# A change to a kernel

A Trainium2 kernel in Tile. Each change is traced through the code before it is run; then its result is given, and at the end why.

## The inputs

From the reference program:

~~~python
D_MODEL = 1024
BATCH = 1
SEQ = 1024
DEPTH = 2
HEAD_DIM = 64
ATTN_HEADS = 8
ATTN_KV_HEADS = 2
ATTN_GROUP = ATTN_HEADS // ATTN_KV_HEADS
WINDOW = 128
ATTN_BLOCK = 128
ROPE_THETA = 10000.0
RET_HEADS = 4
RET_DK = 64
RET_DV = 64
RET_CHUNK = 128
GLA_HEADS = 4
GLA_DK = 32
GLA_DV = 64
GLA_CHUNK = 64
GLA_GATE_RANK = 16
GLA_GATE_NORMALIZER = 16.0
EPS = 1e-6
ATTN_W = ATTN_HEADS * HEAD_DIM
RET_W = RET_HEADS * RET_DV
GLA_W = GLA_HEADS * GLA_DV
D_MIX = ATTN_W + RET_W + GLA_W
IN_SIZES = (
    ATTN_HEADS * HEAD_DIM, ATTN_KV_HEADS * HEAD_DIM, ATTN_KV_HEADS * HEAD_DIM, ATTN_W,
    RET_HEADS * RET_DK, RET_HEADS * RET_DK, RET_HEADS * RET_DV, RET_W,
    GLA_HEADS * GLA_DK, GLA_HEADS * GLA_DK, GLA_HEADS * GLA_DV, GLA_W,
    GLA_GATE_RANK,
)
D_IN = sum(IN_SIZES)
IN_SPLITS = [int(s) for s in np.cumsum(IN_SIZES)[:-1]]
kernel_name = "hymba_style_swa_retention_gla_hybrid"
_drawn_inputs = setup_inputs
def setup_inputs(seed: int = 0) -> dict:
    key = jax.random.key(seed)
    ks = jax.random.split(key, 16)
    f32 = jnp.float32
    x = jax.random.normal(ks[0], (BATCH, SEQ, D_MODEL), f32)
    c = jax.random.normal(ks[1], (BATCH, D_MODEL), f32)
    positions = jnp.broadcast_to(jnp.arange(SEQ, dtype=jnp.int32)[None, :], (BATCH, SEQ))
    w_mod = jax.random.normal(ks[2], (DEPTH, D_MODEL, 3 * D_MODEL), f32) * (0.5 * D_MODEL ** -0.5)
    b_mod = jax.random.normal(ks[3], (DEPTH, 3 * D_MODEL), f32) * 0.01
    pre_norm_gain = 1.0 + 0.02 * jax.random.normal(ks[4], (DEPTH, D_MODEL), f32)
    post_norm_gain = 1.0 + 0.02 * jax.random.normal(ks[5], (DEPTH, D_MODEL), f32)
    w_in = jax.random.normal(ks[6], (DEPTH, D_MODEL, D_IN), f32) * (D_MODEL ** -0.5)
    attn_sinks = 0.5 * jax.random.normal(ks[7], (DEPTH, ATTN_HEADS), f32)
    gla_gate_w = jax.random.normal(ks[8], (DEPTH, GLA_GATE_RANK, GLA_HEADS * GLA_DK), f32) * (GLA_GATE_RANK ** -0.5)
    gla_gate_b = 0.01 * jax.random.normal(ks[9], (DEPTH, GLA_HEADS * GLA_DK), f32)
    gla_norm_gain = 1.0 + 0.02 * jax.random.normal(ks[10], (DEPTH, GLA_DV), f32)
    w_out = jax.random.normal(ks[11], (DEPTH, D_MIX, D_MODEL), f32) * (D_MIX ** -0.5)
    return {"x": x, "c": c, "positions": positions, "w_mod": w_mod, "b_mod": b_mod,
            "pre_norm_gain": pre_norm_gain, "post_norm_gain": post_norm_gain, "w_in": w_in,
            "attn_sinks": attn_sinks, "gla_gate_w": gla_gate_w, "gla_gate_b": gla_gate_b,
            "gla_norm_gain": gla_norm_gain, "w_out": w_out}
def setup_inputs(seed=0):
    import zlib
    import numpy as np
    out = dict(_drawn_inputs(seed))
    spreads = {}
    factors = {'b_mod': 2.88,
     'pre_norm_gain': 3.588,
     'post_norm_gain': 6.445,
     'attn_sinks': 22.73,
     'gla_gate_b': 8.0,
     'gla_norm_gain': 8.0}
    for name, (base, spread) in spreads.items():
        noise = np.random.default_rng([zlib.crc32(name.encode()), seed]).standard_normal(out[name].shape)
        drawn = base * np.exp(spread * noise) if base else spread * noise
        out[name] = __import__('jax').numpy.asarray(drawn.astype(out[name].dtype))
    for name, factor in factors.items():
        out[name] = (out[name] * factor).astype(out[name].dtype)
    return out
~~~

## The kernel

This version passes the check below. Parts that the changes do not touch are left out, as marked.

~~~python
import math
from contextlib import ExitStack, contextmanager
import numpy as np
import concourse.bass as bass
import concourse.tile as tile
from concourse import bass_utils, mybir
from concourse._compat import with_exitstack
F32 = mybir.dt.float32
F32R = mybir.dt.float32r
I32 = mybir.dt.int32
AF = mybir.ActivationFunctionType
ALU = mybir.AluOpType
AX = mybir.AxisListType
P = 128
# ... lines 15 to 50 left out
def host_constants():
# ... lines 52 to 72 left out
    c["ones"] = np.ones((P, 4), f)
    r = np.ones((P, 256), f)
# ... lines 75 to 86 left out
    def add(self, name, on, run, after=(), take=(), give=(), rank=None, at=0.0, size=0):
        bias, e = TWEAK.get(str(name), (0.0, None))
        on = {e: on[e]} if e else on
        after = [a if isinstance(a, tuple) and isinstance(a[-1], float) else (a, 0.0) for a in after]
# ... lines 91 to 146 left out
def trunk(ctx: ExitStack, tc: tile.TileContext, ins, cst, out):
# ... lines 148 to 155 left out
    cp = ctx.enter_context(tc.tile_pool(name="const", bufs=1))
    bp = ctx.enter_context(tc.tile_pool(name="big", bufs=1))
    gp = ctx.enter_context(tc.tile_pool(name="work", bufs=2))
    skew(cp, "cpad", CPAD)
    skew(gp, "gpad", GPAD)
    ps = ctx.enter_context(tc.tile_pool(name="psum", bufs=3, space=bass.MemoryType.PSUM))
# ... lines 162 to 204 left out
    def mult(dst, lhsT, rhs, start, stop, cost=None):
        T.matmul(dst, lhsT, rhs, start=start, stop=stop)
        if cost is not None:
            clk[0] += cost
            return
        n = 1
        for d in rhs.shape[1:]:
            n *= d
        c = n / 2400.0
        if rhs.dtype == F32R:
            c = max(c, 0.107 if lhsT.shape[-1] > 64 else 0.055)
        else:
            c = max(4 * c, 0.21 if n > 2 else 0.03)
        clk[0] += c
# ... lines 219 to 293 left out
    ones = cload("ones", eng=A)
    allones = ones[:, 0:1].to_broadcast((P, P))
    pos_i = gp.tile([8, P], I32, tag="t1", name="posi", bufs=B1)
    A.dma_start(pos_i, pos_in.rearrange("o (t p) -> (o t) p", p=P))
    freq = cload("freq", eng=A)
    c_act = cp.tile([P, 8], F32, name="c_act")
    th0 = small(8)
    A.activation(th0, c_nat, AF.Tanh, scale=0.5)
    V.scalar_tensor_tensor(c_act, th0, 1.0, c_nat, ALU.add, ALU.mult)
    V.tensor_scalar(c_act, c_act, 0.5, None, ALU.mult)
    mhalf = cp.tile([P, 8], F32, name="mhalf")
    V.memset(mhalf, -0.5)
    xs = dr.tile([NT, P, D], F32, name="xs")
    mixS = dr.tile([NT, P, 2, KT, P], F32, name="mixS")
    mixF = dr.tile([NT, P, KT, P], F32, name="mixF")
    aoS = dr.tile([NT, P, 4, P], F32, name="aoS")
    sgS = dr.tile([NT, P, 256], F32, name="sgS")
    srS = dr.tile([NT, P, 256], F32, name="srS")
    twS = dr.tile([4, 4, P, 512], F32, name="twS")
    tabS = dr.tile([NP_, P, 2, 256], F32, name="tabS")
    modc = {}
    modg = {}
    def mod_rows(l, j, eng=nc.sync):
        rows = t1()[0:16, 0:P]
        eng.dma_start(rows[0:8, :], b_mod[l:l + 1, j * D:(j + 1) * D].rearrange("o (k p) -> (o k) p", p=P))
        eng.dma_start(rows[8:16, :], pre_g[l:l + 1, :].rearrange("o (k p) -> (o k) p", p=P))
        return rows
    def mod_rows_t(rows, pool=aux):
        pr = pool()
        transp(pr[:, 0:16], rows, ident[0:16, 0:16])
        rc = small(16)
        V.tensor_copy(rc, pr[:, 0:16])
        return rc
    def mod_cols(l, j, hh, pm, rc):
        res = modc[(l, j)]
        ks = slice(4 * hh, 4 * hh + 4)
        if j == 0:
            V.tensor_tensor(res[:, ks], pm[:, 0:4], rc[:, ks], ALU.add)
        else:
            col = small(4)
            V.tensor_tensor(col, pm[:, 0:4], rc[:, ks], ALU.add)
            V.scalar_tensor_tensor(res[:, ks], col, 1.0, rc[:, 8 + 4 * hh:12 + 4 * hh], ALU.add, ALU.mult)
    def mod_tile(l, j):
        modc[(l, j)] = cp.tile([P, KT], F32, name=nm(f"mod{j}"), tag=f"mod{j}")
    rc0 = []
    def mod_third(l, j):
        wv = w_mod[l].rearrange("(p k) n -> p k n", k=KT)
        if j < 2:
            mod_tile(l, j)
            rows = mod_rows(l, j)
            yield lat("mod1", l)
            rc = mod_rows_t(rows)
        else:
            res = cp.tile([P, D], F32, name=nm("modg"), tag="modg")
            modg[l] = res
        wts = []
        def part(hh, k):
            wt = stage()
            c0 = j * D + 512 * hh
            dma("lwm", wt, wv[:, k, c0:c0 + 512])
            return wt
        for hh in range(2):
            c0 = j * D + 512 * hh
            acc = gp.tile([P, 512], F32, tag="acc", name=nm("acc"), bufs=1)
            if j == 2:
                G.memset(acc, 0.0)
                nc.sync.dma_start(acc[0:1, :], b_mod[l:l + 1, c0:c0 + 512])
            for k in range(KT):
                if wts:
                    wt = wts.pop()
                else:
                    wt = part(hh, k)
                    yield lat("mod2", l)
                n = KT * hh + k + 1
                if n < 2 * KT:
                    wts.append(part(n // KT, n % KT))
                if k == 0 and j < 2:
                    V.tensor_scalar(acc, wt, c_act[:, k:k + 1], None, ALU.mult)
                else:
                    V.scalar_tensor_tensor(acc, wt, c_act[:, k:k + 1], acc, ALU.mult, ALU.add)
                if k < KT - 1:
                    yield lat("mod2", l)
            yield lat("mod3", l)
# ... lines 377 to 383 stand in the diff
            else:
                mult(pm, allones, acc, True, True)
                gain = stage()
                nc.sync.dma_start(gain, post_g[l:l + 1, 512 * hh:512 * hh + 512].to_broadcast((P, 512)))
                V.tensor_tensor(res[:, 512 * hh:512 * hh + 512], pm, gain, ALU.mult)
            yield lat("mod5", l)
        flag(("mod", l, j), lat("mod6", l))
    def mod_all(l, js, after=None):
        if after is not None:
            yield (0.0, after)
        else:
            yield L["ms"]
        for j in js:
            yield from mod_third(l, j)
    sincos = cp.tile([P, NT, 2, 64], F32, name="sincos")
    TWO_PI = 2.0 * math.pi
    def cw_consts(scale):
        rest = TWO_PI
        cs = []
        for _ in range(4):
            e = math.floor(math.log2(abs(rest))) if rest else 0
            q = 2.0 ** (e - 10)
            v = math.floor(rest / q) * q
            cs.append(v)
            rest -= v
        return [v * scale for v in cs]
    MAGIC = 1.5 * 2.0 ** 23
    posf = cp.tile([P, 8], F32, name="posf")
    def angle_steps(ang, nn):
        PIF = float(np.nextafter(np.float32(math.pi), np.float32(0)))
        def whole(scale):
            V.tensor_scalar(nn, ang, scale, MAGIC, ALU.mult, ALU.add)
        def turns():
            V.tensor_scalar(nn, nn, MAGIC, None, ALU.subtract)
        def less(cv):
            V.scalar_tensor_tensor(ang, nn, -cv, ang, ALU.mult, ALU.add)
        for n in (4096.0, 1.0):
            yield lambda n=n: whole(1.0 / (TWO_PI * n))
            yield turns
            for cv in cw_consts(n):
                yield lambda cv=cv: less(cv)
        yield lambda: V.tensor_scalar(ang, ang, PIF, -PIF, ALU.min, ALU.max)
    def tables_T():
        for p in range(NP_):
            yield L["tt1"]
            rep_ = t2()
            V.tensor_copy(rep_.rearrange("p (s t h k) -> p s t h k", s=2, t=2, h=4),
                          sincos[:, 2 * p:2 * p + 2, :, 0:32].rearrange("p t s k -> p s t k").unsqueeze(3)
                          .to_broadcast((P, 2, 2, 4, 32)))
            yield L["tt2"]
            pt = aux()
            for i in range(4):
                transp(pt[:, i * P:(i + 1) * P], rep_[:, i * P:(i + 1) * P], ident)
            tb = t2()
            A.activation(tb, pt, AF.Copy, scale=0.125)
            yield from pause("ya")
            nc.sync.dma_start(tabS[p], tb.rearrange("p (s n) -> p s n", s=2))
    gnc = cp.tile([P, DEPTH], F32, name="gnc")
    def unit(l, name):
        at = OUT_AT if name[0] == "o" else TURNED_AT if name in TURNED else PLAIN_AT
        return place(PLACE[l][name], at, 320 if name == ("gg" if l else "rq") else 256)
    queue, flying = [], []
    def convert():
        conv, st = flying.pop(0)
        conv(*st)
    def loader(l):
        while queue or flying:
            if queue:
                n, issue, conv = queue.pop(0)
                while flying and sum(len(s) for _, s in flying) + n > LAG + 1:
                    convert()
                flying.append((conv, issue()))
                yield L["ld1m"] if manual[0] else lat("ld1", l)
            else:
                convert()
                yield L["ld2m"] if manual[0] else lat("ld2", l)
        loading[0] = False
    loading = [False]
    def drain():
        while queue:
# ... lines 464 to 477 left out
    def load(l, name, first=None, kcs=range(KT // 2), later=False):
# ... lines 479 to 492 left out
        def conv(kc, st, sg=None):
# ... lines 494 to 499 left out
            elif first is not None:
# ... lines 501 to 620 left out
    def project(dst, l, t, w, n=256, ks=range(KT)):
        if ks[-1] == KT - 1:
            await_flag(("hT", l, t))
        c = slice((t % 2) * P, (t % 2) * P + P)
# ... lines 625 to 672 left out
    def modulated(l, t, j, x, by, lo_by):
# ... lines 674 to 676 left out
        for k in range(4):
            kt = 4 * j + k
            ks = slice(k * P, (k + 1) * P)
# ... lines 680 to 686 left out
        for i, h_ in enumerate(hf):
            ks = slice(2 * i, 2 * i + 2) if by == "S" else slice(0, 4)
            hv = h_.rearrange("p (k n) -> p k n", k=4)[:, ks]
            ko = slice(4 * j + ks.start, 4 * j + ks.stop)
# ... lines 691 to 751 left out
    for a in ORDER:
# ... lines 753 to 755 left out
        elif a[0] == "q":
# ... lines 757 to 775 left out
    def first_gates():
# ... lines 777 to 818 left out
        def rows_out(i):
            def run(e, u):
                if ("rs", i) not in cell:
                    cell[("rs", i)] = t2()
                c = slice(256 * u, 256 * u + 256)
# ... lines 824 to 826 left out
        def rows_turned(i):
            def run():
                cell[("rt", i)] = aux()
                for b in range(4):
                    bs = slice(b * P, (b + 1) * P)
# ... lines 832 to 837 left out
        def rows_end(i):
            ks, gs = slice(2 * i, 2 * i + 2), slice(8 + 2 * i, 10 + 2 * i)
# ... lines 840 to 872 left out
        def norm(t, after=(), at_=0.0):
# ... lines 874 to 891 left out
        def modulate(p, i):
            ks = slice(2 * i, 2 * i + 2)
            cuts = ((0, P), (P, 2 * P)) if (p, i) == (0, 0) else ((0, 2 * P),)
            def mod(e, c0, c1):
# ... lines 896 to 898 left out
                for u in range(2):
                    kt, c = 2 * i + u, slice(256 * u + c0, 256 * u + c1)
# ... lines 901 to 939 left out
        def gate_product(t, i):
            c = slice((t % 2) * P, (t % 2) * P + P)
# ... lines 942 to 970 left out
                V.tensor_tensor(ga[:, 1], cell[("pm", t)][:, 256:272], f(ga[:, 0]), ALU.subtract)
# ... lines 972 to 1095 left out
        sn, cs = sincos[:, :, 0, :], sincos[:, :, 1, :]
        def sines(e):
            rv = ang[0].rearrange("p (t k) -> p t k", t=NT)
            A.activation(cs, rv, AF.Sin, scale=0.5)
            A.activation(sn, rv, AF.Sin)
        def cosine(e):
            V.scalar_tensor_tensor(cs, cs, -2.0, cs, ALU.mult, ALU.mult)
            V.tensor_scalar(cs, cs, 1.0, None, ALU.add)
# ... lines 1104 to 1106 left out
        def gw_load(l):
            if not gwf:
                gwf.append(t1())
            c = slice(P * l, P * l + P)
# ... lines 1111 to 1153 left out
    stR = cp.tile([P, 2, P], F32, name="stR")
    stG = cp.tile([P, 4, 64], F32, name="stG")
    stC = cp.tile([P, 64], F32, name="stC")
    gz = {}
    def gla_tiles():
        for b in range(2):
# ... lines 1160 to 1164 left out
            else:
                gz["sc"] = [z_[:, 1024 * j:1024 * j + 1024].rearrange("p (c h q) -> p c h q", c=2, h=4)
                            for j in range(2)]
    def rotary(dst, src, nh, t, kind):
        s4 = src.rearrange("p (h c k) -> p h c k", h=nh, c=2)
        sn = sincos[:, t, 0, kind * 32:kind * 32 + 32]
        cs = sincos[:, t, 1, kind * 32:kind * 32 + 32]
# ... lines 1172 to 1174 left out
        V.tensor_tensor(d4, s4, cs.unsqueeze(1).unsqueeze(1).to_broadcast((P, nh, 2, 32)), ALU.mult)
# ... lines 1176 to 1203 left out
    def attn_rot(l, hf, g, w_):
        sn, cs = t2(), t2()
        for s, d in ((0, sn), (1, cs)):
# ... lines 1207 to 1209 left out
        for c in range(2):
            pm = mm()
            project_T(pm, l, hf, w_, c * P)
            V.tensor_tensor(u[c], pm, cs, ALU.mult)
# ... lines 1214 to 1234 left out
    def attn_two(l, ts, g, q):
# ... lines 1236 to 1245 left out
        for t in ts:
            pss[t] = [aux(), aux()]
            n = P if t == 0 else 2 * P
            cols = slice((t + 1) * P - n, (t + 1) * P)
            for j in range(2):
                qc = slice(P * (t % 4), P * (t % 4) + P)
                for i, (a, b) in enumerate(PASSES):
                    for r in range(2):
                        rr = slice(64 * r, 64 * r + 64)
# ... lines 1255 to 1293 left out
        po = aux()
        for i, t in enumerate(ts):
            for q_, (vt, pvv) in enumerate(mv[t]):
                for r in range(2):
                    mult(po[64 * r:64 * r + 64, 256 * i:256 * i + 256].rearrange("p (j n) -> p j n", j=2),
                         vt[:, 64 * r:64 * r + 64], h4(pvv)[:, r:4:2, :], q_ == 0, q_ == len(mv[t]) - 1, 0.215)
        ao = t2()
        copy("aoc", ao, po)
# ... lines 1302 to 1304 left out
    def store_mix(l, ts, kt0, src):
        def cols(d, *i):
            return d[(slice(ts[0], ts[1] + 1), slice(None)) + i].rearrange("t p k q -> p t k q")
        def four(x):
            return x.rearrange("p (t k q) -> p t k q", t=2, k=2)
        if l == DEPTH - 1 and ts[0] >= PLAIN:
            mf = t2()
            copy("mf", mf, src)
            dma("smh", cols(mixF, slice(kt0, kt0 + 2)), four(mf))
# ... lines 1314 to 1316 left out
        dma("smh", cols(mixS, 0, slice(kt0, kt0 + 2)), four(f(mh)))
        dma("sml", cols(mixS, 1, slice(kt0, kt0 + 2)), four(f(ml)))
    def head_norm_gate(l, ts, po, gate, scale, eps, kt0):
# ... lines 1320 to 1322 left out
        A.activation(sq, po, AF.Square)
# ... lines 1324 to 1328 left out
        V.tensor_tensor(heads(g1), heads(po), r.unsqueeze(2).to_broadcast((P, 8, 64)), ALU.mult)
# ... lines 1330 to 1361 left out
        yield lat("gz1", l)
        if t >= 4:
            yield (0.0, ("z", l, 0))
        pt = aux()
        transp(pt[0:48, 0:P], f(ga).rearrange("p a n -> p (a n)"), ident)
        A.activation(gat[l][0:48, (t % 4) * P:(t % 4 + 1) * P], pt[0:48, 0:P], AF.Copy)
        flag(("ga", l, t), lat("gz2", l))
    las = {}
    def gla_z(l, i):
        z = aux()
        mult(z, gwt[:, l, :], gat[l], True, True)
        flag(("z", l, i))
        return z
    def gla_abs(z):
        e, la = t2(), t2()
        A.activation(e, z, AF.Abs)
        V.tensor_scalar(la, z, 0.0, None, ALU.min)
        return e, la
    absz = {}
    def gla_log(l, i):
        if (l, i) not in absz:
            for t in range(4 * i, 4 * i + 4):
                yield (0.0, ("ga", l, t))
            yield (0.0, "gwt")
            absz[(l, i)] = gla_abs(gla_z(l, i))
        e, la = absz[(l, i)]
        A.activation(e, e, AF.Exp, scale=-1.0)
        yield from pause("yt")
        A.activation(e, e, AF.Ln, bias=1.0)
        yield from pause("ya")
        V.tensor_tensor(la, la, e, ALU.subtract)
        V.tensor_scalar(la, la, 1.0 / 16.0, None, ALU.mult)
        las[(l, i)] = la
        flag(("la", l, i), lat("gl1", l))
    dec = {}
    def b32(ap):
        return ap.rearrange("p (b i) -> p b i", i=32)
    def b16(ap):
        return ap.rearrange("p (m i) -> p m i", i=16)
    def cb32(ap):
        return ap.rearrange("p (c b i) -> p c b i", c=2, i=32)
    def gla_decays(l, p):
        yield (0.0, ("la", l, p // 2))
        if p > 0:
            yield (0.0, ("dec0", l, p - 1))
        la = las[(l, p // 2)][:, 256 * (p % 2):256 * (p % 2) + 256]
        lc, bc = t1(), t1()
        dA, dB, dC = t2(), t2(), t2()
        g = gp.tile([P, 2, 25], F32, tag="gs", name=nm("gs"), bufs=2)
        bw = dA[:, 0:256]
        V.tensor_scalar(lc, la, LOG_CLAMP, None, ALU.max)
        G.memset(g, 0.0)
        V.tensor_tensor_scan(bw, rmask, la, 0.0, ALU.mult, ALU.add)
        V.tensor_tensor_scan(bc, rmask, lc, 0.0, ALU.mult, ALU.add)
        ends = b32(bw)[:, :, 31:32]
        V.tensor_tensor(b32(dA[:, 256:512]), ends.to_broadcast((P, 8, 32)), b32(bw), ALU.subtract)
        yield lat("gda", l)
        mid = gp.tile([P, 32], F32, tag="mid", name=nm("mid"), bufs=1)
        V.scalar_tensor_tensor(mid, lc[:, 4::8], 0.5, bc[:, 3::8], ALU.mult, ALU.add)
        V.tensor_tensor(dB[:, 0:256].rearrange("p (b i) -> p b i", i=8), bc.rearrange("p (b i) -> p b i", i=8),
                        mid.unsqueeze(2).to_broadcast((P, 32, 8)), ALU.subtract)
        half = b32(bw)[:, :, 15:16].to_broadcast((P, 8, 16))
        eng("ak0").tensor_tensor(dC[:, 0:128].rearrange("p (m i) -> p m i", i=8),
                                 mid[:, 0::2].unsqueeze(2).to_broadcast((P, 16, 8)), b16(bc)[:, :, 0:8], ALU.subtract)
        eng("ak1").tensor_tensor(b16(dC[:, 128:256]), b32(bw)[:, :, 16:32], half, ALU.subtract)
        eng("ak2").tensor_tensor(b16(dC[:, 256:384]), half, b32(bw)[:, :, 0:16], ALU.subtract)
        eng("ak3").tensor_tensor(b16(dB[:, 256:512]), mid[:, 1::2].unsqueeze(2).to_broadcast((P, 16, 16)), b16(bc),
                                 ALU.subtract)
        yield lat("gdb", l)
        B4 = cb32(bw)[:, :, :, 31]
        V.tensor_copy(g[:, :, 8:19:5], B4[:, :, 1:4])
        V.tensor_tensor(g[:, :, 12:18:5], g[:, :, 8:14:5], B4[:, :, 2:4], ALU.add)
        V.tensor_tensor(g[:, :, 16:17], g[:, :, 12:13], B4[:, :, 3:4], ALU.add)
        for c in range(2):
            V.tensor_tensor_scan(g[:, c, 21:25], ones[:, 0:4], B4[:, c], 0.0, ALU.mult, ALU.add)
        yield lat("gdc", l)
        A.activation(g, g, AF.Exp)
        A.activation(dA, dA, AF.Exp)
        A.activation(dB, dB, AF.Exp)
        A.activation(dC[:, 0:384], dC[:, 0:384], AF.Exp)
# ... lines 1442 to 1447 stand in the diff
            yield (0.0, ("core", l, p - 1))
        dA, dB, dC, g = dec[(l, p)]
        flag(("dec0", l, p))
        kxz, kdz, scz = gz["kx"], gz["kd"], gz["sc"][p % 2]
        q, k = qk[:, 0:256], qk[:, 256:512]
        a1, ad = t2(), t2()
        V.tensor_tensor(a1, qk, dA, ALU.mult)
        V.tensor_tensor(ad, qk, dB, ALU.mult)
        q1, k1 = a1[:, 0:256], a1[:, 256:512]
        yield lat("gca", l)
        eng("kd0").tensor_tensor(b16(kdz[:, 0])[:, :, 0:8], b16(k)[:, :, 0:8],
                                 dC[:, 0:128].rearrange("p (m i) -> p m i", i=8), ALU.mult)
        eng("kd1").tensor_tensor(b32(kdz[:, 1])[:, :, 0:16], b32(k)[:, :, 0:16], b16(dC[:, 256:384]), ALU.mult)
        eng("kd2").tensor_tensor(b16(kdz[:, 2, 0:128]), b32(q)[:, :, 16:32], b16(dC[:, 128:256]), ALU.mult)
        def grown(i, at, src, by):
            d = kxz[:, i].rearrange("p c (b i) -> p c b i", i=32)[:, :, at]
            n = d.shape[2]
            eng(f"kx{i}").tensor_tensor(d, cb32(src)[:, :, at], by.unsqueeze(3).to_broadcast((P, 2, n, 32)), ALU.mult)
        grown(3, slice(0, 4), k1, g[:, :, 16:20])
        grown(2, slice(2, 4), q1, g[:, :, 3:14:10])
        grown(0, slice(0, 2), k1, g[:, :, 8:10])
        copy("kx1", kxz[:, 1].rearrange("p c (b i) -> p c b i", i=32)[:, :, 0:4:2], cb32(k1)[:, :, 0:4:2])
        yield lat("gcb", l)
        qb = t1()
        eng("qb").tensor_tensor(cb32(qb), cb32(q1), g[:, :, 20:24].unsqueeze(3).to_broadcast((P, 2, 4, 32)), ALU.mult)
        yield lat("gc2", l)
        pt = aux()
        for c in range(2):
            transp(pt[:, c * P:(c + 1) * P], kxz[:, 3, c], ident)
        kbn = t1()
        A.activation(kbn, pt[:, 0:256], AF.Copy)
        for c in range(2):
            while opened[0] > 1:
                yield 0.2
            sp = [aux() for _ in range(4)]
            hold[0] = turn_of[0]
            cs, ms = slice(P * c, P * c + P), slice(8 * c, 8 * c + 8)
# ... lines 1485 to 1503 stand in the diff
            for h in range(4):
                d, z_ = sp[h], scz[:, c, h]
                A.activation(z_[0:64, 32:P], d[0:64, 160:256], AF.Copy)
                V.copy_predicated(z_, mask2[:, 0:P], d[:, 0:P])
                copy("gcx", z_[64:96, 96:P], d[64:96, 256:288])
                V.copy_predicated(b32(z_)[:, :, 16:32], mask2[:, P:P + 4].unsqueeze(2).to_broadcast((P, 4, 16)),
                                  b16(d[:, 288:352]))
            yield lat("gc3", l)
        yield lat("gc4", l)
        both_ = aux()
        opened[0] += 1
        for c in range(2):
            t = 2 * p + c
            v = vs[c]
            if c:
                yield lat("gc6", l)
            if t > 0:
# ... lines 1521 to 1530 stand in the diff
                    mult(pst[32 * h:32 * h + 32, 0:64], kbn[:, c * P + 32 * h:c * P + 32 * h + 32],
                         v[:, 64 * h:64 * h + 64], True, True, 0.03)
                V.scalar_tensor_tensor(stC, stC, g[:, c, 24:25], pst[:, 0:64], ALU.mult, ALU.add)
                eng("stx").tensor_tensor(stG, stC.unsqueeze(1).to_broadcast((P, 4, 64)),
                                         hmask.unsqueeze(2).to_broadcast((P, 4, 64)), ALU.mult)
                flag(("stG", l, t + 1), lat("gc5", l))
        opened[0] -= 1
        flag(("core", l, p))
        job(gla_out(l, (2 * p, 2 * p + 1), both_))
    def gla_out(l, ts, po):
        yield from head_norm_gate(l, ts, po, gates_of(sgS, ts, "lsg"), 1.0 / 64.0, EPS, 6)
    def ret_rot(t, src, dec_):
        r = t1()
        rotary(r, src, 4, t, 1)
        eng("rdec").tensor_tensor(h4(r), h4(r), dec_.unsqueeze(2).to_broadcast((P, 4, 64)), ALU.mult)
        return r
    def ret_two(l, ts, qkv):
        yield lat("rc1", l)
        tts = {}
        for t in ts:
            q, k, v = qkv[t]
            pt = aux()
            for j in range(2):
                transp(pt[:, j * P:(j + 1) * P], q[:, j * P:(j + 1) * P], ident)
                transp(pt[:, (2 + j) * P:(3 + j) * P], k[:, j * P:(j + 1) * P], ident)
            tts[t] = t2()
            copy("rT", tts[t], pt)
        yield lat("rc2", l)
        sp = [aux(), aux()]
        for i, t in enumerate(ts):
# ... lines 1561 to 1568 stand in the diff
            for c in range(2):
                V.tensor_tensor(h4(scs[t])[:, c:4:2], sp[c][:, 256 * i:256 * i + 256].rearrange("p (h q) -> p h q", h=2),
                                causal.unsqueeze(1).to_broadcast((P, 2, P)), ALU.mult)
        yield lat("rc3", l)
        both_ = aux()
        opened[0] += 1
        for i, t in enumerate(ts):
            if t > 0:
                yield (0.0, ("stR", l, t))
            _, k, v = qkv[t]
# ... lines 1579 to 1598 stand in the diff
        job(ret_out(l, ts, both_))
    def ret_out(l, ts, po):
        yield from head_norm_gate(l, ts, po, gates_of(srS, ts, "lsr"), 4.0 / 64.0, 4.0 * EPS, 4)
    def y_half(l, t, nh, mixt, ss, yg):
        pm = mm()
        w0, w1 = used(l, f"o{2 * nh}"), used(l, f"o{2 * nh + 1}")
        accum(pm.rearrange("p (s n) -> p s n", s=2),
              lambda a, k: mixt[:, a, k, :], lambda b, k: both(w0[:, b, k, 0:256], w1[:, b, k, 0:256]))
        A.activation(yg, pm, AF.Square, accum_out=ss[:, nh:nh + 1])
        V.tensor_tensor(yg, pm, modg[l][:, 512 * nh:512 * nh + 512], ALU.mult)
    def y_last(l, mixt, ss, yg):
        s3 = small(3)
        for u in range(2):
            pm = mm()[:, 0:256]
            w = used(l, f"o{2 + u}")
            accum(pm, lambda a, k: mixt[:, a, k, :], lambda b, k: w[:, b, k, 0:256])
            c = slice(256 * u, 256 * u + 256)
            A.activation(yg[:, c], pm, AF.Square, accum_out=s3[:, u:u + 1])
            if u == 0:
                V.tensor_tensor(s3[:, 2:3], ss[:, 0:1], s3[:, 0:1], ALU.add)
                V.tensor_tensor(yg[:, c], pm, modg[l][:, 512 + 256 * u:768 + 256 * u], ALU.mult)
        r = rstd2(s3[:, 1:3])
        V.tensor_tensor(yg[:, c], pm, modg[l][:, 768:1024], ALU.mult)
        return r
    def load_mix(l, t):
        if t < 2:
            await_flag(("s", l, 1, t))
        for k in range(4):
            await_flag(("mix1", l, t, k))
        for kt0 in (4, 6):
            await_flag(("mix", l, t, kt0))
        mixt = mix_tile()
        for a in range(2):
            dma("lmix", f(mixt[:, a]), mixS[t, :, a])
        return mixt
    def finish(l, t, ss, yg, r=None):
        r = rstd2(ss) if r is None else r
        xt = [t2(), t2()]
        for j in range(2):
            sl = slice(512 * j, 512 * j + 512)
            dma("lx", xt[j], x_in[0, t * P:(t + 1) * P, sl] if l == 0 else xs[t, :, sl])
            V.scalar_tensor_tensor(xt[j], yg[j], r, xt[j], ALU.mult, ALU.add)
            dma("sx", out[0, t * P:(t + 1) * P, sl] if l == DEPTH - 1 else xs[t, :, sl], xt[j])
        yield lat("fin1", l)
        if l + 1 < DEPTH:
            yield from pre(l + 1, t, xt)
    def need_mix(l, t):
        for k in range(4):
            await_flag(("mix1", l, t, k))
        for kt0 in (4, 6):
            await_flag(("mix", l, t, kt0))
    def mpart(t, c):
        x = t2()
        dma("lmix", x.rearrange("p (k q) -> p k q", k=4), mixF[t, :, 4 * c:4 * c + 4, :])
        return x
    def slots(b):
        return b[:, :, 0:4, :], b[:, :, 4:8, :]
    class Two:
        def __init__(self, ab):
            self.ab = ab
        def __getitem__(self, i):
            return self.ab[i[1]][i[2] // 2][i[0], i[2] % 2, i[3]]
    def mix_ahead(m):
        l = DEPTH - 1
        for t in range(2):
            for k in range(4):
                yield (0.0, ("mix1", l, t, k))
            for kt0 in (4, 6):
                yield (0.0, ("mix", l, t, kt0))
        yield L["ma"]
        for t in range(2):
            m[t] = load_mix(l, t)
        flag("ahead")
    def last_output(l, ahead):
        gcol = [modg[l][:, 0:512], modg[l][:, 512:1024]]
        def kept():
            return gp.tile([P, 4, 129], F32, tag="smx", name=nm("kept"), bufs=SMB).rearrange("p h q -> p (h q)")[:, 0:512]
        def waste():
            return gp.tile([P, 512], F32, tag="acc", name=nm("sq"), bufs=1)
        def add(dst, bank, s):
            V.tensor_tensor(dst, bank, s, ALU.add)
        yg, ss = {}, {}
        def summed(t, nh, bank, s, c=slice(0, 512), i=None):
# ... lines 1682 to 1688 left out
            def rest():
# ... lines 1690 to 1693 left out
                yield L[("u2h" if c != slice(0, 512) else "u2") + z]
# ... lines 1695 to 1697 left out
        def end(t, n=2):
            z = "z" if n == 3 else "y" if t == NT - 2 else ""
            xt = [t2(), t2()]
            for j in range(2):
                sl = slice(512 * j, 512 * j + 512)
# ... lines 1703 to 1790 left out
        def prod(dst, a, name, start=True, stop=True, c=slice(0, 512)):
# ... lines 1792 to 1829 left out
        for p in range(1, NP_):
# ... lines 1831 to 1876 left out
            h0, h1 = slice(0, 256), slice(256, 512)
# ... lines 1878 to 1888 left out
    def layer(l):
# ... lines 1890 to 1927 left out
        G.memset(stR, 0.0)
# ... lines 1929 to 2004 left out
        def rows(d, hf, *i):
            return d[(slice(4 * hf, 4 * hf + 4), slice(None)) + i].rearrange("t p q -> p t q")
        def gate(g, hf, kk, pm):
# ... lines 2008 to 2021 left out
            ts = ms = slice(0, 4)
            if l == DEPTH - 1:
                t0 = max(PLAIN - 4 * hf, 0)
                if t0 < 4:
                    dma("sm0", rows(mixF, hf, k)[:, t0:4], tiles(ao, slice(t0, 4)))
                ts = slice(0, min(t0 + 1, 4)) if t0 else slice(0, 4, 2)
                ms = slice(0, 2) if few else ts
# ... lines 2029 to 2034 left out
        for hf in range(2):
            for g in range(2):
                attn_rot(l, hf, g, used(l, f"aq{g}"))
                pump()
                if hf:
                    if l == DEPTH - 1 and g == 0:
                        sw_first("W00")
                    elif l == DEPTH - 1:
# ... lines 2043 to 2152 left out
~~~

## The check

Each version is built for the chip and then run in the instruction-level simulator with its race detector on. The run must end, and the outputs must be finite and agree with the reference within bounds. A version can fail by a data race, a semaphore race, a deadlock, NaN or inf, wrong values, a read of memory that it has not written, or a refusal by the build. The simulator fills memory that was never written with NaN and refuses most reads of bytes that still belong to an earlier tile. Tile gives a tile its slot at its first write; tiles of one tag take their slots in the order in which the code first writes them, while other ready work may be reordered; a deadlock over slots is found when the kernel is built. The race detector takes semaphore waits and drains, with what follows from them, as order. Queue order serves between TensorE's matmuls and transposes, except in the row-tile case below; on another engine it does not order a compute instruction's write after an earlier compute instruction's read, whatever the distance. It also counts as data races, when nothing orders them, two engines on one PSUM bank and 32-partition quadrant, reads included; two matmuls from different row tiles of one tiling mode into one bank and quadrant; and two Pool instructions in which different Q7 cores both read or both write the same 16 partitions, the cores being counted from each operand's start partition. A wait on an engine's compute instruction covers its earlier compute instructions. Most reads of SBUF or PSUM bytes last written under another tensor's name are refused, padding included.

## Change 1, to the kernel above

~~~diff
--- before.py
+++ after.py
@@ -377,7 +377,9 @@
             pm = aux()
             if j < 2:
                 for b in range(4):
-                    mult(pm[:, b:b + 1], acc[:, b * P:(b + 1) * P], ones[:, 0:1], True, True)
+                    for u in range(2):
+                        o = slice(64 * u, 64 * u + 64)
+                        mult(pm[o, b:b + 1], acc[:, b * P:(b + 1) * P][:, o], ones[:, 0:1], True, True, 0.105)
                 mod_cols(l, j, hh, pm, rc)
                 if j == 0:
                     flag(("modh", l, hh), lat("mod4", l))
@@ -1442,6 +1444,7 @@
         dec[(l, p)] = (dA, dB, dC, g)
         flag(("dec", l, p), lat("gd3", l))
     QSC = 32.0 ** -0.5
+    TILE = 0.042
     def gla_core(l, p, qk, vs):
         yield (lat("gc1", l), ("dec", l, p))
         if p:
@@ -1485,19 +1488,21 @@
             q8 = b16(ad[:, 0:256])[:, ms]
             for i in range(5):
                 for h in range(4):
-                    r = slice(32 * h, 32 * h + 32)
-                    d = sp[h]
-                    if i == 0:
-                        mult(d[:, 192:256], kxz[r, 0, c], kxz[r, 2, c, 64:128], True, True, 0.061)
-                    elif i == 1:
-                        mult(d[:, 160:352].rearrange("p (b i) -> p b i", i=96)[:, :, 0:32], kxz[r, 1, c],
-                             cb32(q1)[r, c, 1:4:2], True, True, 0.061)
-                    elif i == 2:
-                        mult(d[:, 288:352], kdz[r, 1, cs], kdz[r, 2, 64 * c:64 * c + 64], True, True, 0.061)
-                    else:
-                        mult(b16(d[:, 0:P])[:, :, 8 * (i - 3):8 * (i - 3) + 8],
-                             (kdz[:, 0], ad[:, 256:512])[i - 3][r, cs], q8[r, :, 8 * (i - 3):8 * (i - 3) + 8],
-                             True, True, 0.061)
+                    for u in range(2 if i else 1):
+                        r, o = slice(32 * h, 32 * h + 32), slice(64 * u, 64 * u + 64)
+                        d = sp[h][o]
+                        if i == 0:
+                            mult(d[:, 192:256], kxz[r, 0, c, o], kxz[r, 2, c, 64:128], True, True, TILE)
+                        elif i == 1:
+                            mult(d[:, 160 + 96 * u:192 + 96 * u], kxz[r, 1, c, o], cb32(q1)[r, c, 1 + 2 * u], True, True,
+                                 TILE)
+                        elif i == 2:
+                            mult(d[:, 288 + 32 * u:320 + 32 * u], kdz[r, 1, cs][:, o],
+                                 kdz[r, 2, 64 * c + 32 * u:64 * c + 32 * u + 32], True, True, TILE)
+                        else:
+                            e = slice(8 * (i - 3), 8 * (i - 3) + 8)
+                            mult(b16(d[:, 0:P])[:, 4 * u:4 * u + 4, e], (kdz[:, 0], ad[:, 256:512])[i - 3][r, cs][:, o],
+                                 q8[r, 4 * u:4 * u + 4, e], True, True, TILE)
                 if i == 1 or i == 3:
                     yield lat("gcs", l)
             hold[0] = None
@@ -1521,10 +1526,14 @@
                 yield (0.0, ("stG", l, t))
             po = both_[:, 256 * c:256 * c + 256]
             if t > 0:
-                mult(po, qb[:, c * P:(c + 1) * P], stG.rearrange("p h d -> p (h d)"), True, False)
+                for u in range(2):
+                    o = slice(64 * u, 64 * u + 64)
+                    mult(po[o], qb[:, c * P:(c + 1) * P][:, o], stG.rearrange("p h d -> p (h d)"), True, False, 0.215)
             for h in range(4):
-                mult(po[:, 64 * h:64 * h + 64], scz[:, c, h], v[:, 64 * h:64 * h + 64],
-                     t == 0, t == 0 or h == 3)
+                for u in range(2):
+                    o = slice(64 * u, 64 * u + 64)
+                    mult(po[o, 64 * h:64 * h + 64], scz[:, c, h, o], v[:, 64 * h:64 * h + 64],
+                         t == 0, t == 0 or h == 3, 0.105)
             if t < NT - 1:
                 pst = aux()
                 for h in range(4):
@@ -1561,8 +1570,10 @@
             for h in range(4):
                 r = slice(64 * (h % 2), 64 * (h % 2) + 64)
                 c = (h // 2) * P
-                mult(sp[h % 2][:, 256 * i + c:256 * i + c + P], tts[t][r, 256 + c:256 + c + P], tts[t][r, c:c + P],
-                     True, True)
+                for u in range(2):
+                    o = slice(64 * u, 64 * u + 64)
+                    mult(sp[h % 2][o, 256 * i + c:256 * i + c + P], tts[t][r, 256 + c:256 + c + P][:, o],
+                         tts[t][r, c:c + P], True, True, 0.105)
         scs = {}
         for i, t in enumerate(ts):
             scs[t] = t2()
@@ -1579,20 +1590,25 @@
             qT, sc = tts[t], scs[t]
             po = both_[:, 256 * i:256 * i + 256]
             for j in range(2):
-                if t > 0:
-                    mult(po[:, j * P:(j + 1) * P], qT[:, j * P:(j + 1) * P], stR[:, j, :], True, False)
+                for u in range(2 if t > 0 else 0):
+                    o = slice(64 * u, 64 * u + 64)
+                    mult(po[o, j * P:(j + 1) * P], qT[:, j * P:(j + 1) * P][:, o], stR[:, j, :], True, False, 0.11)
                 for h in (2 * j, 2 * j + 1):
-                    mult(po[:, 64 * h:64 * h + 64], sc[:, h * P:(h + 1) * P], v[:, 64 * h:64 * h + 64],
-                         t == 0, t == 0 or h % 2 == 1)
+                    for u in range(2):
+                        o = slice(64 * u, 64 * u + 64)
+                        mult(po[o, 64 * h:64 * h + 64], sc[:, h * P:(h + 1) * P][:, o], v[:, 64 * h:64 * h + 64],
+                             t == 0, t == 0 or h % 2 == 1, 0.105)
             if t < NT - 1:
                 pst = aux()
-                for j in range(2):
-                    mult(pst[:, j * P:(j + 1) * P], k[:, j * P:(j + 1) * P], v[:, j * P:(j + 1) * P], True, True)
+                for h in range(4):
+                    e = slice(64 * h, 64 * h + 64)
+                    mult(pst[64 * (h % 2):64 * (h % 2) + 64, 64 * (h // 2):64 * (h // 2) + 64], k[:, e], v[:, e], True,
+                         True, 0.06)
                 for c in range(2):
                     r = slice(64 * c, 64 * c + 64)
                     blk = stR[r, :, 64 * c:64 * c + 64]
                     V.tensor_tensor(blk, blk,
-                                    pst[r, 0:256].rearrange("p (j n) -> p j n", j=2)[:, :, 64 * c:64 * c + 64], ALU.add)
+                                    pst[r, 0:P].rearrange("p (j n) -> p j n", j=2), ALU.add)
                 V.tensor_tensor(stR, stR, cdt.unsqueeze(2).to_broadcast((P, 2, P)), ALU.mult)
                 flag(("stR", l, t + 1), lat("rc4", l))
         opened[0] -= 1
~~~

### Trace

1. The diff, hunk by hunk.
- `mod_third`: each column sum into `pm[:, b:b + 1]` becomes two matmuls of 64 output partitions, `pm[o, b:b + 1]`.
- `TILE = 0.042`: a cost constant that feeds only `clk[0]`.
- `gla_core` scores: the five matmul groups into `sp[h]` write only 64-partition halves `sp[h][o]` and, for i=1 to 4, narrower column ranges.
- `gla_core` output: the `qb`·`stG` and `scz`·`v` matmuls into `po` are split by `u`.
- `ret_two` scores: matmuls into `sp[h % 2]` are split by `u`.
- `ret_two` output: `po` matmuls are split; the `pst` matmuls become four 64×64 products packed into columns 0:128; the read of `pst` changes.
No pool, tag or tile size changes.

2. `mod_third`. For u=0 the stationary operand is `acc[:, bP:(b+1)P][:, 0:64]`, with K=128 and M=64, into partitions 0:64. For u=1 it is columns 64:128 into partitions 64:128. Each has start and stop, so nothing accumulates. `mod_cols` reads `pm[:, 0:4]`, written in full by 4×2 matmuls. The Trainium skill, TensorE: Matmul & The Clock Gate, allows output column positions 0/32/64/96; 64 is legal.

3. GLA scores, what is written in `sp[h]` (lo = partitions 0:64, hi = 64:128).
- i=0: `range(2 if i else 1)` gives u=0 only: lo, 192:256.
- i=1: u=0 lo, 160:192, from q1 block 1; u=1 hi, 256:288, from q1 block 3. The old view put block 1 at 160:192 and block 3 at 256:288, the same pairing.
- i=2: u=0 lo, 288:320; u=1 hi, 320:352. The rhs columns `64c+32u` match the old 64 columns cut in two.
- i=3,4: m=0..3 with e=0:8 and 8:16 fill lo, 0:64; m=4..7 fill hi, 64:128.
Not written any more: hi 0:64, lo 64:128, lo 320:352, hi 288:320, hi 160:256, lo 256:288.

4. GLA scores, what is read.
- `A.activation(z_[0:64, 32:P], d[0:64, 160:256], AF.Copy)`: lo 160:192 from i=1 and lo 192:256 from i=0. Covered.
- `copy("gcx", z_[64:96, 96:P], d[64:96, 256:288])`: i=1, u=1 wrote hi 256:288. Covered.
- `V.copy_predicated(z_, mask2[:, 0:P], d[:, 0:P])`: the operand spans 128 partitions × columns 0:128. Lo 64:128 and hi 0:64 have no writer under this tile.
- `V.copy_predicated(..., b16(d[:, 288:352]))`: the operand spans all 128 partitions. Lo 320:352 and hi 288:320 have no writer under this tile.

5. Do the values survive? The contents of `mask2` are in left-out lines. The i=3,4 products use q and k scaled about `mid` for blocks of 8 and 16, which points to near-diagonal blocks, and those lie in lo 0:64 and hi 64:128. The i=2 products are the first half of a 32-block of k against the second half of the same block of q: key rows 0:64 pair with query blocks 0,1 (288:320). If the mask selects only these, the numbers in `z_` stay as before.

6. Is the read itself allowed? The loop at `for h in range(4): d, z_ = sp[h], scz[:, c, h]` is unchanged, so `d` is the whole tile. `sp = [aux() for _ in range(4)]` takes fresh tiles in a rotating pool. The first `gla_core` (l=0, p=0, c=0) runs after `tables_T`, `gla_z` and `pt = aux()` have used `aux` tiles; `gla_z` writes a whole `z` and `tables_T` writes 512 columns. So lo 64:128 of the bank given to `sp[0]` was last written under another tile's name, or never. The access pattern `d[:, 0:P]` names those bytes whatever the mask says; the predicate gates the write into `z_`, and the source stream still covers the full pattern. The check refuses most reads of bytes last written under another tensor's name. How the simulator treats masked-off source elements of `copy_predicated` is not printed, and the Trainium skill does not say. On the printed lines this is a read of foreign bytes at h=0, c=0, p=0, l=0, on every schedule.

7. Row tiles in the scores. Head h uses rows `32h:32h+32` and its own tile `sp[h]`, so four row tiles go to four banks. Within `sp[h]`, u=0 and u=1 share the row tile and differ in quadrants. Old mode was 32×128, new is 32×64; a neighbouring matmul of another row tile of that mode into the same bank does not occur within the loop.

8. GLA output flags. The Trainium skill, PSUM — Partial Sum Buffer, says a first matmul clears the written-bits over its bank on the quadrants it writes only. For t=1 (c=1): u=0 starts quadrants 0,1 at columns 256:512, u=1 starts quadrants 2,3 and leaves the u=0 bits set. The h=0..3 matmuls with `t == 0` false then add on both halves. For t=0 every matmul starts and overwrites its own 64 columns; cleared bits leave earlier data. For t=7 the same as t=1. The c=0 group is complete before c=1 clears bits, since matmuls complete in program order. All operands have K=128, one row tile. Sums are as before.

9. Retention scores. Rows `64*(h % 2)` go to `sp[h % 2]`: h=0,2 share row tile 0 and bank `sp[0]`; h=1,3 share row tile 64 and `sp[1]`. For i=0, columns 0:128 and 128:256 are written on both halves; i=1 writes 256:512. The reader `sp[c][:, 256 * i:256 * i + 256]` finds every byte written.

10. Retention output. For t>0, j=0: both halves start at columns 0:128 of `po`, heads 0,1 add at 0:64 and 64:128. Then j=1 starts, clearing bits of a finished group, and heads 2,3 add at 128:256. For t=0, `range(0)` skips the state product and each head matmul starts. Correct per half.

11. Retention state. h=0 → lo 0:64, h=1 → hi 0:64, h=2 → lo 64:128, h=3 → hi 64:128. The read `pst[r, 0:P]` as (j=2, n=64) gives for c=0 heads 0 and 2, for c=1 heads 1 and 3. The old read took head 2j+c, the same. Shape [64, 2, 64] matches `blk`; both start at partition 64c. All of `pst[:, 0:128]` is written before the read.

12. Weighing. Steps 2 and 7 to 11 close on printed lines: legal tile positions, flags per quadrant, full coverage of what is read. A build refusal of the 32×64 tile shape is not indicated by any printed line. One fault remains: the two `copy_predicated` sources span quarter-regions of `sp[h]` that step 3 shows unwritten. The first met is `d[:, 0:P]` in the first `gla_core`. The doubt is whether masked-off elements count as read. The forecast is a refused read of bytes not written under the tile.

Verdict before the run: it reads memory that it has not written, or goes out of bounds (chance of passing: 17 in 100).

### Result

The version read memory that it had not written, or went out of bounds.

~~~text
RuntimeError: Attempt to read data for psum tensor aux_410_2569 (id: 114) accessed memory that's potentially conflicting with
  - aux_378_2366 (line 178, id: 106)
~~~

## Trying a fix

Step 6 found it: aux_410_2569 is a score tile `sp[h]`, and aux_378_2366 (line 178, id 106) an earlier tile whose bytes remain. Both `copy_predicated` sources must name only the written halves; splitting those reads keeps the smaller matmuls.

~~~diff
--- before.py
+++ after.py
@@ -1510,8 +1510,13 @@
                 d, z_ = sp[h], scz[:, c, h]
                 A.activation(z_[0:64, 32:P], d[0:64, 160:256], AF.Copy)
-                V.copy_predicated(z_, mask2[:, 0:P], d[:, 0:P])
+                for u in range(2):
+                    o = slice(64 * u, 64 * u + 64)
+                    V.copy_predicated(z_[o, o], mask2[o, o], d[o, o])
                 copy("gcx", z_[64:96, 96:P], d[64:96, 256:288])
-                V.copy_predicated(b32(z_)[:, :, 16:32], mask2[:, P:P + 4].unsqueeze(2).to_broadcast((P, 4, 16)),
-                                  b16(d[:, 288:352]))
+                for u in range(2):
+                    o, bs = slice(64 * u, 64 * u + 64), slice(2 * u, 2 * u + 2)
+                    V.copy_predicated(b32(z_)[o, bs, 16:32],
+                                      mask2[o, P + 2 * u:P + 2 * u + 2].unsqueeze(2).to_broadcast((64, 2, 16)),
+                                      b16(d[o, 288 + 32 * u:320 + 32 * u]))
             yield lat("gc3", l)
         yield lat("gc4", l)
~~~

Each source now equals a region written by i=2, 3 or 4: 64 by 64 on the diagonal and 32 columns per half. Tile count and slots stay as they are. The values rest on `mask2` selecting nothing outside these halves, which is likely because the old full copies would otherwise overwrite the off-diagonal blocks. A race or slot deadlock in the split matmuls may have been hidden by the first fault; that is the larger doubt. Chance of passing: 77 in 100.

The patched version passed the check.

The patched version passed, which shows that the refused read was one of the two `copy_predicated` sources and that no race was hidden; it was not run on a chip. The message does not say which of the two it was, and neither was narrowed alone. A slot deadlock could not have been hidden, as the try feared: it is found when the kernel is built, and the failing version was already running. The patch cures the fault and leaves the change's matmuls whole. What it gives up is two `copy_predicated` per head, which become four. It relied on a guess about `mask2`, whose values are in left-out lines; the agreeing outputs support it.

## Why change 1 failed

The deciding rule comes from the check: most reads of PSUM bytes last written under another tensor's name are refused. The two runs add that the source pattern of a `copy_predicated` counts in full, not only where the predicate selects. Before the change the score matmuls had 128 output partitions over columns 0:128 and 288:352, so the full sources were covered. On a chip, the failing version does harm only if `mask2` selects the stale quarters, which the passing run makes unlikely.

The trace in hindsight. Steps 3, 4 and 6 decided it. The doubt of steps 6 and 12 is settled for the simulator: only the two `copy_predicated` patterns were narrowed and the refusal went away, so masked-off source elements count as read, given step 5's guess that `mask2` selects none of the unwritten ones. The patched version keeps every hunk of the change, so the 32×64 tile builds, and the flags and coverage of steps 2 and 8 to 11 hold in that run. Step 5's guess about `mask2` is supported, since nothing outside the halves is copied any more and the outputs agree. Step 6's trip, l=0, p=0, c=0, h=0, rested on pool rotation in left-out lines; the message does not confirm it.

To carry over. When matmuls into a rotating PSUM tile are narrowed to the partitions and columns thought useful, list the written regions and compare them with the full source pattern of every unchanged reader, `copy_predicated` included.
